# A change to a kernel

A Trainium2 kernel in Tile. Each change is traced through the code before it is run; then its result is given, and at the end why.

## The inputs

From the reference program:

~~~python
D_MODEL = 1024
BATCH = 1
SEQ = 256
DEPTH = 2
CTX_LEN = 256
GRID_W = 64
NORM_EPS = 1e-6
GDN_HEADS = 8
GDN_HEAD_DIM = 128
GDN_WIDTH = GDN_HEADS * GDN_HEAD_DIM
GDN_CHUNK = 64
QKV_CONV = 5
CMLP_GROUPS = 4
CMLP_CHUNK = 128
CMLP_WIDTH = 512
CMLP_GROUP_DIM = CMLP_WIDTH // CMLP_GROUPS
POOL_WINDOWS = (2, 4, 8, 16)
POOL_GROUPS = 4
POOL_WIDTH = 512
POOL_GROUP_DIM = POOL_WIDTH // POOL_GROUPS
N_BRANCH = 3
IN_SIZES = (GDN_WIDTH, GDN_WIDTH, GDN_WIDTH, GDN_WIDTH, 2 * GDN_HEADS, 2 * GDN_HEADS,
            CMLP_WIDTH, CMLP_WIDTH, POOL_WIDTH, N_BRANCH * D_MODEL)
IN_COLS = sum(IN_SIZES)
N_EXPERTS = 16
EXPERT_FF = 1024
EC_CAPACITY = 2
kernel_name = 'hybrid_gdn_cmlp_pool_ecmoe_dit'
~~~

The reference program's inputs, by name, type and shape:

~~~text
x: float32 [1, 256, 1024]
c: float32 [1, 1024]
ctx: float32 [1, 256, 1024]
c_ctx: float32 [1024]
w_ada: float32 [2, 1024, 6144]
b_ada: float32 [2, 6144]
norm1_w: float32 [2, 1024]
norm2_w: float32 [2, 1024]
w_in: float32 [2, 1024, 8736]
qkv_conv_w: float32 [2, 5, 3072]
gdn_a_log: float32 [2, 2, 8]
gdn_dt_bias: float32 [2, 2, 8]
gdn_norm_w: float32 [2, 128]
cmlp_ln_w: float32 [2, 512]
cmlp_ln_b: float32 [2, 512]
cmlp_w_s: float32 [2, 4, 128, 128]
cmlp_b_s: float32 [2, 4, 128]
pool_w: float32 [2, 4, 128, 128]
pool_scale: float32 [2, 512]
w_br_a: float32 [2, 1024, 1024]
w_br_b: float32 [2, 512, 1024]
w_br_c: float32 [2, 512, 1024]
w_out: float32 [2, 1024, 1024]
w_router: float32 [2, 1024, 16]
w_gate: float32 [2, 16, 1024, 1024]
w_up: float32 [2, 16, 1024, 1024]
w_down: float32 [2, 16, 1024, 1024]
final_norm_w: float32 [1024]
~~~

## The kernel

This version passes the check below. Parts that the changes do not touch are left out, as marked.

~~~python
import numpy as np
import concourse.bass as bass
from concourse import mybir
F32 = mybir.dt.float32
F32R = mybir.dt.float32r
U32 = mybir.dt.uint32
I32 = mybir.dt.int32
AF = mybir.ActivationFunctionType
ALU = mybir.AluOpType
AX = mybir.AxisListType
PSUM = bass.MemoryType.PSUM
DRAM = bass.MemoryType.DRAM
D = 1024
EPS = 1e-6
NH = 8
WINDOWS = (2, 4, 8, 16)
NE = 16
CAP = 32
BIG = 1e30
COL_Q, COL_K, COL_V, COL_Z = 0, 1024, 2048, 3072
COL_AB = 4096
COL_U, COL_VG, COL_P = 4128, 4640, 5152
COL_G = 5664
LEVELS = (1, 2, 4, 8, 16)
C_ID, C_ONE, C_CUM, C_NB, C_NM, C_IC, C_PX, C_IOTA, C_PCOL = 0, 128, 256, 512, 768, 1088, 1120, 1632, 1888
C_LEN = 1890
# ... lines 27 to 51 left out
        same = (r // (2 * b)) == (q // (2 * b))
# ... lines 53 to 62 left out
def _col_tiles(w):
    l, k, c = w.shape
    t = w.reshape(l, k // 512, 4, 128, c // 256, 256).transpose(0, 4, 1, 3, 2, 5)
    return np.ascontiguousarray(t).reshape(l, c // 256, k // 512, 128, 1024)
def _in_tiles(w):
    l = w.shape[0]
    ab = w[:, :, COL_AB:COL_AB + 32].reshape(l, 8, 128, 32).transpose(0, 2, 1, 3)
    return _col_tiles(np.concatenate([w[:, :, :COL_AB], w[:, :, COL_AB + 32:]], axis=2)), np.ascontiguousarray(ab)
def _ada_tiles(w):
    l = w.shape[0]
    t = w.reshape(l, 8, 128, 3, 2, 1024).transpose(0, 3, 4, 1, 2, 5)
    first = w[:, :, 0:2048].reshape(l, 8, 128, 2, 2, 512).transpose(0, 4, 1, 2, 3, 5).reshape(l, 2, 8, 128, 1024)
    return np.ascontiguousarray(np.concatenate([first[:, None], t[:, 1:]], axis=1))
def _expert_tiles(w):
    l, e = w.shape[:2]
    return np.ascontiguousarray(w.reshape(l, e, 4, 2, 128, D).transpose(0, 1, 2, 4, 3, 5)).reshape(l, e, 4, 128, 2 * D)
# ... lines 79 to 108 left out
PAGE = 2048
PAGES = 25
UNIT = 32
class Tl:
    def __init__(s, prog, shape, dt, space, name, lim):
        s.prog, s.shape, s.dt, s.space, s.name, s.lim = prog, list(shape), dt, space, name, lim
        n = 1
        for d in shape[1:]:
            n *= d
        s.n = n
        s.size = -(-n // UNIT) * UNIT
        s.addr, s.alive, s.left, s.first, s.last = None, False, 0, None, None
        s.writes, s.reads, s.pe = [], [], None
# ... lines 122 to 137 left out
class Page:
    def __init__(s, i, dt, cls=None):
        s.i, s.dt, s.cls, s.tile = i, dt, cls, None
    def real(s, prog):
        if s.tile is None:
            s.tile = prog.pool.tile([128, PAGE], s.dt, tag=f"page{s.i}", bufs=1, name=f"page{s.i}")
        return s.tile
class View:
    def __init__(s, tile, chain=()):
        s.tile, s.chain = tile, chain
    def __getitem__(s, i):
        return View(s.tile, s.chain + ((0, i),))
    def rearrange(s, pat, /, **kw):
        return View(s.tile, s.chain + ((1, pat, kw),))
    def bitcast(s, dt):
        return View(s.tile, s.chain + ((2, dt),))
    def to_broadcast(s, sh):
        return View(s.tile, s.chain + ((3, sh),))
    def rows(s, off, dims):
        return View(s.tile, s.chain + ((4, off, dims),))
    def ap(s, addr):
# ... lines 159 to 171 left out
    def real(s):
        return s.ap(s.tile.addr)
# ... lines 174 to 176 left out
    def __init__(s, prog, eng):
        s.prog, s.eng = prog, eng
    def __getattr__(s, fn):
        return lambda *a, **k: s.prog.record(s.eng, fn, a, k)
# ... lines 181 to 197 left out
class Prog:
    def __init__(s, nc, pool, banks, limits):
        s.nc, s.pool, s.banks = nc, pool, banks
        s.probe = Page(0, F32).real(s)
        s.ops, s.bias, s.gate, s.win, s.limits = [], 0, 0, limits["window"], limits
        s.tensor, s.vector, s.scalar, s.gpsimd = (Eng(s, (e,)) for e in ("pe", "dve", "act", "pool"))
        s.sync = Eng(s, ("dma",))
        s.ad = Eng(s, ("act", "dve"))
        s.av = Eng(s, ("act", "dve"))
    def tile(s, shape, dt=F32, name="", lim=None):
        return View(Tl(s, shape, dt, "sbuf", name, lim))
    def bank(s, name="", lim="ps"):
        return View(Tl(s, [128, 512], F32, "psum", name, lim))
    def dram(s, ap, name=""):
        t = Tl(s, list(ap.shape), F32, "dram", name, None)
        t.addr = ap
        return View(t)
# ... lines 215 to 218 left out
        op.succ, op.tiles, op.deps = [], {}, set()
# ... lines 220 to 269 left out
        def free(ap):
            n = 1
            for d in tuple(ap.shape)[1:]:
                n *= d
            return n
        def views():
            for v in list(op.a) + list(op.k.values()):
                if not isinstance(v, View) and hasattr(v, "shape") and hasattr(v, "ap"):
                    yield v
# ... lines 279 to 307 left out
    def order(s):
# ... lines 309 to 311 left out
        N = len(ops)
# ... lines 313 to 321 left out
        use = lambda t: ([("ps", 1)] if t.space == "psum" else [("sb", t.size)]) + (
            [(t.lim, 1)] if t.lim in s.limits else [])
        tiles = []
# ... lines 325 to 404 left out
        def release(t):
            t.alive = False
            for r, z in use(t):
                prof[r][front[0]:t.last + 1] -= z
            give(t, t.addr)
# ... lines 410 to 421 left out
        same = {"pe": 0.0, "act": 155.0, "dve": 130.0, "pool": 105.0, "dma": 1000.0}
# ... lines 423 to 427 left out
        def backlog(o, x):
            return sum(ops[y[1]].cost[o] for y in ready[o] if y < x and len(ops[y[1]].eng) == 1 and not started[y[1]])
# ... lines 430 to 539 left out
    def emit(s, out):
        eng = {"pe": s.nc.tensor, "act": s.nc.scalar, "dve": s.nc.vector, "pool": s.nc.gpsimd, "dma": s.nc.sync}
        r = lambda v: v.real() if isinstance(v, View) else v
        for op in out:
            a, k, fn = [r(v) for v in op.a], {n: r(v) for n, v in op.k.items()}, op.fn
            if fn == "copy":
                fn = "tensor_copy"
                if op.on == "act":
                    a, fn = a + [AF.Copy], "activation"
            if fn == "scale":
                if op.on == "act":
                    fn, a, k = "activation", a[:2] + [AF.Copy], dict(scale=a[2])
                else:
                    fn, a, k = "tensor_scalar", a + [None], dict(op0=ALU.mult)
            if fn == "affine":
                if op.on == "act":
                    fn, a, k = "activation", a[:2] + [AF.Identity], dict(scale=a[2], bias=a[3])
                else:
                    fn, k = "tensor_scalar", dict(op0=ALU.mult, op1=ALU.add)
            op.inst = getattr(eng[op.on], fn)(*a, **k)
ROOMY = 8
CREDIT, REFILL, START = 320.0, 256 / 3700.0, 250.0
XAT = (3, 7)
CALLS = (-3, -1)
EAT = 8
EARLY = 2
FIRST = -600
SPLIT = (0, 0)
LAST = (1, 0)
GATE = 3
LATE = 300
ORDER = ((), (0,1), (2,3), ())
FILL = (1,)
TURNS = ("bsbspbsbsbpbpbpb", "sspssp")
ROOM = dict(w=0, wa=0)
EVERY = (0.7, 1.0)
NY = 1
WIN = (2000, 1200, 5000)
class Mix:
    def __init__(s, l, k, full):
        s.l, s.k, s.full = l, k, full
        s.off, s.qoff = 256 * k, 256 * k if l == 0 else 0
        s.ya = [None] * 4
class Net:
    def __init__(s, tc, t, out, dbg=None):
        s.tc, s.t, s.out = tc, t, out
    def act(s, out, in_, func, **kw):
        s.nc.scalar.activation(out, in_, func, **kw)
    def tt(s, out, a, b, op, eng=None):
        (eng or s.nc.vector).tensor_tensor(out, a, b, op=op)
    def mm(s, out, lhsT, rhs, start, stop, chk=True):
        s.nc.tensor.matmul(out, lhsT, rhs, start=start, stop=stop, skip_group_check=not chk)
    def bc_rows(s, ap, off, dims):
        if isinstance(ap, View):
            return ap.rows(off, dims)
        return bass.AP(tensor=ap.tensor, offset=ap.offset + off, ap=[[0, 128]] + dims)
    def mod_rows(s, l, k, c):
        return s.modd[l][c // 2].rows((64 * (c % 2) + k) * 512, [[32 * 512, 2], [1, 512]])
    def bank(s, name):
        return s.p.bank(name)
    def rsqrt(s, out, x, shape):
        V = s.nc.vector
        y = s.p.tile([128] + shape, F32, name="rq")
        p = s.p.tile([128] + shape, F32, name="rq")
        V.tensor_scalar(out.bitcast(I32), x.bitcast(I32), -0.5, float(0x5f3759df), op0=ALU.mult, op1=ALU.add)
        for _ in range(2):
            s.tt(y, out, out, ALU.mult)
            s.tt(y, y, x, ALU.mult)
            V.tensor_scalar(p, y, 0.375, -1.25, op0=ALU.mult, op1=ALU.add)
            s.tt(p, p, y, ALU.mult)
            V.scalar_tensor_tensor(out, p, 1.875, out, op0=ALU.add, op1=ALU.mult)
    def rms_scale(s, out, ss):
        v = s.p.tile([128, 2], F32, name="rm")
        s.nc.vector.tensor_scalar(v, ss, 1.0 / D, EPS, op0=ALU.mult, op1=ALU.add)
        s.rsqrt(out, v, [2])
    def run(s):
        tc, t = s.tc, s.t
        limits = dict(w=3, hi=4, wa=4, wi=16, we=18, fill=0.94, window=800, spare=0, clock=4096 / 1.2, share=0.5, room=ROOM)
        with tc.tile_pool(name="sb", bufs=1) as sb, tc.tile_pool(name="ps", bufs=1, space=PSUM) as ps, \
                tc.tile_pool(name="dram", bufs=1, space=DRAM) as dp, tc.manual_schedule():
            banks = [ps.tile([128, 512], F32, name=f"bank{i}") for i in range(8)]
            s.p = s.nc = Prog(tc.nc, sb, banks, limits)
            s.modd = [[s.p.dram(dp.tile([128, 512], F32, name=f"mod{l}{g}")) for g in range(3)] for l in range(2)]
            s.rowsd = [[s.p.dram(dp.tile([48, 256], F32, name=f"rows{l}{k}")) for k in range(2)] for l in range(2)]
            s.record()
            s.p.emit(s.p.order())
    def record(s):
        nc, t, p = s.nc, s.t, s.p
        craw = p.tile([128, 8, 2], F32, name="craw")
        nc.sync.dma_start(craw, t["cs"])
        s.cst = p.tile([128, C_LEN], F32, name="cst")
        nc.sync.dma_start(s.cst[:, 0:C_CUM], t["cst"][:, 0:C_CUM])
        c = s.cst
        s.ident = c[:, C_ID:C_ID + 128]
# ... lines 634 to 639 left out
        s.iota = c[:, C_IOTA:C_IOTA + 256]
        s.pcol = c[:, C_PCOL:C_PCOL + 2]
        s.cs32 = p.tile([128, 8, 32], F32, name="cs32")
        nc.vector.memset(s.cs32, 0.0)
        cth = p.tile([128, 8, 2], F32, name="cth")
        s.act(cth, craw, AF.Tanh, scale=0.5)
        nc.vector.tensor_scalar(cth, cth, 0.5, 0.5, op0=ALU.mult, op1=ALU.add)
        s.tt(s.cs32[:, :, 0:2], cth, craw, ALU.mult)
        s.sel4 = p.tile([4, 4, 32], F32, name="sel4")
        nc.vector.tensor_copy(s.sel4, s.ident[0:4, 0:4, None].to_broadcast([4, 4, 32]))
        s.xs = [None, None]
        s.rows = [t["ctx"], t["x"]]
        s.xin = [p.tile([128, 2, D], F32, name="xin") for _ in range(2)]
        s.small = {}
        for n, sh in (("n1", [128, 2, 8]), ("conv", [128, 2, 24, 5]), ("psc", [128, 2, 4]), ("wr", [128, 2, 8, 16]),
                      ("alog", [128, 2, 16]), ("dtb", [128, 2, 16]), ("gnw", [128, 2])):
            s.small[n] = p.tile(sh, F32, name="sm_" + n)
        nc.sync.dma_start(s.small["n1"], t["n1"])
        s.A1 = p.tile([128, 2, 2, 8], F32, name="A1")
        s.B1 = p.tile([128, 2, 2, 8], F32, name="B1")
        s.later, s.calls, s.halves, s.shT, s.shw = [], 0, 0, {}, {}
        s.selA = p.tile([128, 2, 2], F32, name="selA")
        i4 = s.ident.rearrange("p (h a r) -> p h a r", h=2, a=2)
        s.tt(s.selA, i4[:, 0, :, 0:2], i4[:, 1, :, 0:2], ALU.add)
        for n, _ in enumerate(s.ada_in(0)):
            if n == EAT:
                s.mark = len(p.ops)
            if n in XAT:
                k = XAT.index(n)
                nc.sync.dma_start(s.xin[k], s.rows[k].rearrange("(t p) d -> p t d", p=128))
        p.bias = LATE
        nc.sync.dma_start(s.cst[:, C_CUM:C_LEN], t["cst"][:, C_CUM:C_LEN])
        for n in ("conv", "psc", "wr", "gnw"):
            nc.sync.dma_start(s.small[n], t[n])
        for n, w in (("alog", 16), ("dtb", 16)):
            nc.sync.dma_start(s.small[n], s.bc_rows(t[n], 0, [[w, 2], [1, w]]))
        p.bias = 0
        s.wr = p.tile([128, 2, 8, 32], F32, name="wr32")
        nc.gpsimd.memset(s.wr, 0.0)
        nc.vector.tensor_copy(s.wr[:, :, :, 0:16], s.small["wr"])
        nc.vector.tensor_scalar(s.small["gnw"], s.small["gnw"], 0.5, None, op0=ALU.mult)
        for l in range(2):
            s.layer(l)
    def pump(s, every):
        s.calls += every
        while s.later and s.calls >= 1:
            s.calls -= 1
            win, s.p.win = s.p.win, 10 ** 9
            if next(s.later[0], None) is None:
                s.later.pop(0)
            s.p.win = win
    def flush(s):
        while s.later:
            s.pump(1)
    def layer(s, l):
# ... lines 695 to 697 left out
        ms = (c, x)
        p.win = WIN[0]
        s.hh = [p.tile([128, 2, 512], F32R, name="hh") for _ in range(4)]
        s.hl = [p.tile([128, 2, 512], F32R, name="hl") for _ in range(4)]
        if l == 0:
            hs = [s.norm_T(m, *s.norm(m)) for m in ms]
        else:
            ns = [s.norm(m) for m in ms]
            hs = [s.norm_T(m, *a) for m, a in zip(ms, ns)]
        for m, h32 in zip(ms, hs):
            s.start(m, h32)
        s.later.append(s.ada(l, ((1, (0, 1)), (2, (0,) if LAST[l] else (0, 1)))))
        if l == 0:
            s.later.append(s.ada_in(1))
        s.every, s.calls = EVERY[l], CALLS[l]
        s.gdn(l, ms, s.side(l, ms))
        s.flush()
        r = s.moe_start(l, (0, 1) if l == 0 else (1,))
# ... lines 716 to 727 left out
    def ada(s, l, parts):
        nc, t = s.nc, s.t
        for g, halves in parts:
            ps = s.bank("ada")
            js = [j for a in halves for j in (2 * a, 2 * a + 1)]
            for k2 in range(4):
                ws = {}
                for kt in (2 * k2, 2 * k2 + 1):
                    for a in halves:
                        w = s.p.tile([128, 2, 512], F32, name="wada", lim="wa")
                        nc.sync.dma_start(w.rearrange("p a b -> p (a b)"), t["w_ada"][l, g, a, kt])
                        ws[kt, a] = w
                if k2 == 0:
                    b = s.p.tile([4, 512], F32, name="bada")
                    nc.sync.dma_start(b, t["b_ada"][l, g * 2048:g * 2048 + 2048].rearrange("(j c) -> j c", j=4))
                    for j in js:
                        s.mm(ps[32 * j:32 * j + 32, :], s.sel4[:, j, :], b, True, False)
                for kt in (2 * k2, 2 * k2 + 1):
                    for j in js:
                        s.mm(ps[32 * j:32 * j + 32, :], s.cs32[:, kt, :], ws[kt, j // 2][:, j % 2, :], False, kt == 7)
                yield 1
                yield 1
            mr = s.p.tile([128, 512], F32, name="mr")
            r = slice(32 * js[0], 32 * js[-1] + 32)
            s.p.av.copy(mr[r, :], ps[r, :])
            nc.sync.dma_start(s.modd[l][g][r, :], mr[r, :])
            if g == 1:
                s.shift(l, mr)
    def shift(s, l, mr):
# ... lines 757 to 761 left out
        s.shT[l] = s.p.tile([128, 2, 8], F32, name="shT")
# ... lines 763 to 768 left out
        part = s.p.tile([128, 2], F32, name="shp")
# ... lines 770 to 773 left out
        s.shw[l] = s.p.tile([128, 2, 16], F32, name="shw")
        nc.vector.tensor_copy(s.shw[l], out[:, 0:64].rearrange("p (r e) -> p r e", r=2)[:, :, 0:16])
    def ada_in(s, l):
        nc, t = s.nc, s.t
        for hf in range(2):
            ps = s.bank("ada")
            for kt in range(8):
                w = s.p.tile([128, 2, 512], F32, name="wada", lim="wi" if l == 0 else "wa")
                nc.sync.dma_start(w.rearrange("p a b -> p (a b)"), t["w_ada"][l, 0, hf, kt])
                if kt == 0:
                    b = s.p.tile([2, 512], F32, name="bada")
# ... lines 785 to 791 left out
            mr = s.p.tile([128, 512], F32, name="mr")
# ... lines 793 to 802 left out
    def wsplit(s, src):
# ... lines 804 to 808 left out
        w = s.p.tile([128, 4, 256], F32, name="w", lim="w")
        nc.sync.dma_start(w.rearrange("p k c -> p (k c)"), src)
        hl = s.p.tile([128, 2, 4, 256], F32R, name="hl", lim="hi")
# ... lines 812 to 817 left out
        s.p.bias = 0
        return hi, lo
    def block(s, x, kt):
        return x[kt] if len(x[0].tile.shape) == 2 else x[kt // 2][:, kt % 2, :]
    def proj(s, src, rng, xh=None, xl=None):
# ... lines 823 to 833 left out
        for u in range(n // 256):
            ps = s.bank("pj")
            v, bl = (ps[:, None, :], (u,)) if n == 512 else (ps.rearrange("p (b c) -> p b c", b=2), (0, 1))
            ops = [(b, 4 * kh + k, k, a, wt, xt) for kh, a in order for b in bl for k in range(4)
                   for wt, xt in ((w[kh][0], xh), (w[kh][0], xl), (w[kh][1], xh))]
            for z, (b, kt, k, a, wt, xt) in enumerate(ops):
                s.mm(v[:, b - bl[0], a[0]:a[1]], wt[:, k, 128 * b:128 * b + 128],
                     s.block(xt, kt)[:, rng.start + a[0]:rng.start + a[1]], z == 0, z == len(ops) - 1, chk=False)
            units.append((v, slice(bl[0], bl[-1] + 1)))
        return units
    def proj_tok(s, src, offs, xh=None, xl=None):
# ... lines 845 to 848 left out
        for o in offs:
            v = s.bank("pj").rearrange("p (b c) -> p b c", b=2)
            ops = [(i, 4 * kh + k, k, wt, xt) for kh, (hi, lo) in enumerate(w) for i in range(2) for k in range(4)
                   for wt, xt in ((hi, xh), (hi, xl), (lo, xh))]
            for z, (i, kt, k, wt, xt) in enumerate(ops):
                s.mm(v[:, i, :], xt[kt // 2][:, kt % 2, o + 128 * i:o + 128 * i + 128], wt[:, k, :], z == 0,
                     z == len(ops) - 1, chk=False)
            out.append(v)
        return out
    def start(s, m, h32):
        m.cl = s.p.tile([128, 2, 8, 16], F32, name="cl")
        s.decays(m.l, m.k, h32, m.cl)
    def gdn(s, l, ms, side):
        p = s.p
        Y, X = [], []
        for r in range(NY):
            Y.append(p.tile([128, 2, 8, 128], F32, name="Y"))
            s.nc.gpsimd.memset(Y[r], 0.0)
            X.append(p.tile([128, 2, 8, 32], F32, name="X64"))
            s.nc.gpsimd.memset(X[r], 0.0)
        full = [m for m in ms if m.full]
        qkv, zs = {}, {}
        def keys():
            for j in range(4):
                qkv[j] = {}
                yield from s.heads_in(l, j, ms, qkv[j])
                for z in ORDER[j]:
                    zs[z] = s.heads_z(l, z, full)
                    yield 1
        import itertools
        work = itertools.chain(keys(), side)
        take = lambda n: [next(work, None) for _ in range(n)]
        take(3)
        sol = {}
        for _ in s.heads_solve(ms, 0, qkv[0], Y[0], X[0], sol):
            take(FILL[0])
        for j in range(4):
            p.win = WIN[1]
            o, now, sol = {}, sol, {}
            while j < 3 and len(qkv.get(j + 1, ())) < len(ms):
                take(1)
            scan = s.scans(ms, j, qkv[j], now, o)
            solve = s.heads_solve(ms, j + 1, qkv[j + 1], Y[(j + 1) % NY], X[(j + 1) % NY], sol) if j < 3 else iter(())
            for c in TURNS[j > 2]:
                if c == "p":
                    take(1)
                else:
                    next(scan if c == "s" else solve, None)
            for g in (scan, solve):
                for _ in g:
                    pass
            while j not in zs:
                take(1)
            for i, m in enumerate(full):
                s.heads_out(m, j, o[m.k], qkv[j][m.k][4], zs[j][i])
        p.win = WIN[2]
        for _ in work:
            pass
    def norm(s, m):
        nc, l, k = s.nc, m.l, m.k
        x = s.xin[k] if l == 0 else s.p.tile([128, 2, D], F32, name="xin")
        ss = s.p.tile([128, 2], F32, name="ss")
        xr = x if l == 0 else s.xs[k]
        h32 = s.p.tile([128, 8, 256], F32, name="h32")
        n = 1 if l == 0 else 2
        part = ss[:, :, None] if n == 1 else s.p.tile([128, 2, n], F32, name="ssh")
        w = D // n
        for i in range(2):
            for h in range(n):
                s.act(h32.rearrange("p a b -> p (a b)")[:, 1024 * i + w * h:1024 * i + w * h + w], xr[:, i, w * h:w * h + w],
                      AF.Square, accum_out=part[:, i, h:h + 1])
        if n > 1:
            nc.vector.reduce_sum(ss, part, axis=AX.X)
        rs = s.p.tile([128, 2], F32, name="rstd")
        s.rms_scale(rs, ss)
        return x, xr, h32, rs
    def norm_T(s, m, x, xr, h32, rs):
        nc, l, k = s.nc, m.l, m.k
        for i in range(2):
            s.p.ad.scale(x[:, i, :], xr[:, i, :], rs[:, i:i + 1])
        ts = slice(m.off, m.off + 256)
        for kk in range(4):
            ps = s.bank("hT").rearrange("p (a b) -> p a b", a=2)
            for a in range(2):
                for i in range(2):
                    kt = 2 * kk + a
                    nc.tensor.transpose(ps[:, a, 128 * i:128 * i + 128], x[:, i, 128 * kt:128 * kt + 128], s.ident)
            for a in range(2):
                kt = 2 * kk + a
                s.p.ad.affine(h32[:, kt, :], ps[:, a, :], s.A1[:, l, k, kt:kt + 1], s.B1[:, l, k, kt:kt + 1])
            s.p.av.copy(s.hh[kk][:, :, ts], h32[:, 2 * kk:2 * kk + 2, :])
            s.tt(s.hl[kk][:, :, ts], h32[:, 2 * kk:2 * kk + 2, :], s.hh[kk].bitcast(F32)[:, :, ts], ALU.subtract,
                 nc.vector)
        return h32
    def decays(s, l, k, h32, cl):
        nc = s.nc
        V = nc.vector
        w = s.p.tile([128, 8, 32], F32, name="wab")
# ... lines 947 to 949 left out
        T = lambda n: s.p.tile([128, 2, 16], F32, name=n)
# ... lines 951 to 977 left out
        ea = s.p.tile([128, 16], F32, name="ea")
        s.act(ea, s.small["alog"][:, l, :], AF.Exp)
        V.tensor_scalar(ea, ea, -1.0, None, op0=ALU.mult)
        g = s.p.tile([128, 2, 16], F32, name="g")
# ... lines 982 to 1000 left out
        rw = s.p.tile([128, 256], F32, name="rw")
        V.tensor_copy(rw[0:48, :], tp[0:48, 0:256])
        nc.sync.dma_start(s.rowsd[l][k], rw[0:48, :])
    def cols32(s, name, ws, xs):
        ps = s.bank(name + "g")
        for r in range(2):
            for g in range(4):
                s.mm(ps[32 * g:32 * g + 32, 0:256], ws[4 * r + g], xs[4 * r + g], r == 0, r == 1)
        part = s.p.tile([128, 256], F32, name=name + "p")
        s.p.av.copy(part, ps[:, 0:256])
        out = s.bank(name)
        for i in range(2):
            s.mm(out[:, 32 * i:32 * i + 32], part[:, 128 * i:128 * i + 128], s.identc, True, True)
        return out
    def conv_silu(s, l, units, blk, out):
        cw = s.small["conv"]
        eng = s.nc.vector
        for v, bs in units:
            nb, n = (bs.stop - bs.start, out.tile.shape[2])
            raw = s.p.tile([128, nb, n], F32, name="raw")
            s.act(raw, v, AF.Copy)
            for b in range(nb):
                st = lambda a: a.rearrange("p (s t) -> p s t", t=256)
                acc, c, x = s.p.tile([128, n], F32, name="acc"), cw[:, l, blk + bs.start + b, :], st(raw[:, b, :])
# ... lines 1025 to 1033 left out
    def to_tokens(s, src, off, name):
        ps = s.bank(name).rearrange("p (t h c) -> p t h c", t=2, h=2)
        for i in range(2):
            for h in range(2):
                s.nc.tensor.transpose(ps[:, i, h, :], src[:, h, off + 128 * i:off + 128 * i + 128], s.ident)
        return ps
    def norms(s, src, n):
        S = n // 256
        q2 = s.p.tile([128, 2, n], F32, name="q2")
# ... lines 1043 to 1049 left out
        part = s.p.tile([128, 128 * S], F32, name="ssp")
# ... lines 1051 to 1054 left out
        out = s.p.tile([128, S, 2, 2], F32, name="ssq")
# ... lines 1056 to 1058 left out
    def win(s, l, first, block):
        return s.t["w_in"][l, (first - 32 * (first > COL_AB)) // 256 + block]
    def heads_in(s, l, j, ms, out):
# ... lines 1062 to 1064 left out
        kf = s.p.tile([128, 2, 512], F32, name="kf")
# ... lines 1066 to 1068 left out
        vf = s.p.tile([128, 2, 512], F32, name="vf")
        s.conv_silu(l, s.proj(col(COL_V), al), 16 + 2 * j, vf)
        vts = []
        for m in ms:
            vts.append(s.p.tile([128, 2, 2, 128], F32, name="vt"))
            s.act(vts[-1], s.to_tokens(vf, m.off, "vp"), AF.Copy)
        yield 1
        qT = s.p.tile([128, 2, qs.stop - qs.start], F32, name="qT")
        s.conv_silu(l, s.proj(col(COL_Q), qs), 2 * j, qT)
        sq = s.norms(qT, qs.stop - qs.start)
# ... lines 1079 to 1081 left out
    def keys(s, m, kf):
        nc = s.nc
        kp = s.to_tokens(kf, m.off, "kp")
        ss = s.p.tile([128, 2, 2], F32, name="ssk")
        for i in range(2):
            for h in range(2):
                sq = s.p.tile([128, 128], F32, name="sq")
                s.act(sq, kp[:, i, h, :], AF.Square, accum_out=ss[:, i, h:h + 1])
        rk = s.p.tile([128, 2, 2], F32, name="rk")
        nc.vector.tensor_scalar(ss, ss, 4.0 * EPS, None, op0=ALU.add)
        s.rsqrt(rk, ss, [2, 2])
        kt = s.p.tile([128, 2, 2, 128], F32, name="kt")
        for i in range(2):
            for h in range(2):
                s.p.ad.scale(kt[:, i, h, :], kp[:, i, h, :], rk[:, i, h:h + 1])
        kps = s.bank("kTp").rearrange("p (h c) -> p h c", h=2)
        for i in range(2):
            for h in range(2):
                nc.tensor.transpose(kps[:, h, 128 * i:128 * i + 128], kt[:, i, h, :], s.ident)
        kT = s.p.tile([128, 2, 256], F32, name="kT")
        s.act(kT, kps, AF.Copy)
        return kt, kT
    def scans(s, ms, j, qkv, sol, o):
        S = None
        for m in ms:
            box = []
            for _ in s.heads_scan(m, j, qkv[m.k], sol[m.k], S, box):
                yield 1
            o[m.k], S = box
    def heads_solve(s, ms, j, qkv, Y, XF, out):
        MT = [s.p.tile([128, 8, 128], F32, name="MT") for d in range(2)]
        part = {}
        for z, m in enumerate(ms):
            part[m.k] = s.products(m, j, qkv[m.k], [a[:, 4 * z:4 * z + 4, :] for a in MT])
            yield 1
        yield from s.inverse(MT, Y, XF)
        out.update({m.k: (Y[:, :, 4 * z:4 * z + 4, :],) + part[m.k] for z, m in enumerate(ms)})
    def products(s, m, j, qkv, MT):
        nc, l, k, full, cl = s.nc, m.l, m.k, m.full, m.cl
        B4 = [128, 2, 2, 128]
        kt, kT, vt, qT, _ = qkv
        col = s.col(cl, j)
        attn = qt = None
        if full:
            attn = s.p.tile([128, 2, 2, 2, 128], F32, name="attn")
            qt = s.p.tile([128, 2, 2, 2, 128], F32, name="qt")
        for i in range(2):
            ts = slice(128 * i, 128 * i + 128)
            E, Eb = s.p.tile(B4, F32, name="E"), s.p.tile(B4, F32, name="Eb")
# ... lines 1131 to 1149 left out
        return attn, qt
    def col(s, cl, j):
        return lambda i, kind: cl[:, i, kind, 4 * j:4 * j + 4].rearrange("p (d h) -> p d h", d=2)
    def heads_scan(s, m, j, qkv, sol, S, out):
        nc, k, full, cl = s.nc, m.k, m.full, m.cl
        V = nc.vector
        B4 = [128, 2, 2, 128]
        kt, kT, vt, _, _ = qkv
# ... lines 1158 to 1160 left out
        if full:
            o = s.p.tile(B4, F32, name="o")
        for n in range(2):
            vb = s.p.tile(B4, F32, name="vb")
            kd = s.p.tile(B4, F32, name="kd")
# ... lines 1166 to 1186 left out
            vn = s.p.tile(B4, F32, name="vn")
# ... lines 1188 to 1207 left out
            S2 = s.p.tile(B4, F32, name="S")
# ... lines 1209 to 1217 left out
            S = S2
            yield 1
        out += [o, S]
    def heads_z(s, l, j, ms):
        B4 = [128, 2, 2, 128]
        out = []
        for zv in s.proj_tok(s.win(l, COL_Z, j), [m.off for m in ms]):
            zv = zv.rearrange("p t (h c) -> p t h c", h=2)
            zs = s.p.tile(B4, F32, name="zs")
            s.act(zs, zv, AF.Tanh, scale=0.5)
            s.nc.vector.scalar_tensor_tensor(zs, zs, 1.0, zv, op0=ALU.add, op1=ALU.mult)
            out.append(zs)
        return out
    def heads_out(s, m, j, o, sq4, zs):
        nc = s.nc
        V = nc.vector
        B4 = [128, 2, 2, 128]
        so = s.p.tile([128, 2, 2], F32, name="so")
        for i in range(2):
            for h in range(2):
                s.act(s.p.tile([128, 128], F32, name="osq"), o[:, i, h, :], AF.Square, accum_out=so[:, i, h:h + 1])
        V.scalar_tensor_tensor(so, so, 1.0 / 128, sq4, op0=ALU.mult, op1=ALU.add)
        ro = s.p.tile([128, 2, 2], F32, name="ro")
# ... lines 1241 to 1244 left out
        yp = s.bank("yp").rearrange("p (h c) -> p h c", h=2)
# ... lines 1246 to 1248 left out
        m.ya[j] = s.p.tile([128, 2, 256], F32, name="ya")
        s.act(m.ya[j], yp, AF.Copy, scale=s.small["gnw"][:, m.l:m.l + 1])
    def inverse(s, MT, Y, XF):
        nc = s.nc
        V = nc.vector
        C4 = [128, 2, 8, 32]
        Q = [slice(32 * q, 32 * q + 32) for q in range(4)]
        flat = lambda a: a.rearrange("p d u c -> p (d u c)")
        units = [(d, u) for d in range(2) for u in range(8)]
        def c4(name):
            return s.bank(name).rearrange("p (d u c) -> p d u c", d=2, u=8)
        YT = s.p.tile(C4, F32, name="Yc")
# ... lines 1261 to 1266 left out
        X = s.p.tile(C4, F32, name="Xc")
        V.transpose(flat(X), flat(YT))
        for lv in range(1, 5):
# ... lines 1270 to 1273 left out
            Pn = s.p.tile(C4, F32, name="Pn")
# ... lines 1275 to 1279 left out
            X2 = s.p.tile(C4, F32, name="Xc")
            s.tt(flat(X2), flat(X), flat(qq), ALU.add)
            X = X2
            YT = s.p.tile(C4, F32, name="Yc")
# ... lines 1284 to 1295 left out
        Pn = s.p.tile([128, 8, 32], F32, name="P32")
# ... lines 1297 to 1302 left out
        yc = s.p.tile([128, 8, 32], F32, name="Y32")
# ... lines 1304 to 1311 left out
        H = (slice(0, 64), slice(64, 128))
# ... lines 1313 to 1316 left out
        Pn = s.p.tile([128, 8, 64], F32, name="P64")
# ... lines 1318 to 1325 left out
    def chunk_mlp(s, l, ms, rng, yb):
        nc, t = s.nc, s.t
        V = nc.vector
        lnw = s.p.tile([128, 512], F32, name="lnw")
        nc.sync.dma_start(lnw, s.bc_rows(t["lnw"], 512 * l, [[1, 512]]))
        lnb = s.p.tile([128, 512], F32, name="lnb")
        nc.sync.dma_start(lnb, s.bc_rows(t["lnb"], 512 * l, [[1, 512]]))
        wsb = s.p.tile([128, 4, 128], F32, name="wsb")
        nc.sync.dma_start(wsb, t["ws"][:, l])
        bsb = s.p.tile([128, 512], F32, name="bsb")
        nc.sync.dma_start(bsb, s.bc_rows(t["bs"], 512 * l, [[1, 512]]))
        vgs = [s.p.tile([128, 2, 512], F32, name="vg") for m in ms]
# ... lines 1338 to 1341 left out
        for vg in vgs:
            mv = s.p.tile([128, 2, 2], F32, name="mv")
            for i in range(2):
                bn = s.p.tile([128, 6], F32, name="bn")
                V.bn_stats(bn, vg[:, i, :])
                V.bn_aggr(mv[:, i, :], bn)
            rs = s.p.tile([128, 2], F32, name="lnr")
            ve = s.p.tile([128, 2], F32, name="ve")
# ... lines 1350 to 1355 left out
        for c in range(2):
            ug = s.p.tile([128, 2, rng.stop - rng.start], F32, name="ug")
# ... lines 1358 to 1360 left out
            for z, vg in enumerate(vgs):
# ... lines 1362 to 1366 left out
                mx = s.p.tile([128, 2, 2, 128], F32, name="mx")
# ... lines 1368 to 1371 left out
    def pooling(s, l, ms, yc):
        nc, t = s.nc, s.t
        pwb = s.p.tile([128, 4, 128], F32, name="pwb")
        nc.sync.dma_start(pwb, t["pw"][:, l])
        pts = [s.p.tile([128, 2, 512], F32, name="pt") for m in ms]
# ... lines 1377 to 1380 left out
        for z, (m, p) in enumerate(zip(ms, pts)):
            for c in range(2):
                if m.k == 0:
                    pm = s.p.tile([128, 2, 2, 256], F32, name="pm")
# ... lines 1385 to 1395 left out
                pl = s.p.tile([128, 2, 256], F32, name="pl")
# ... lines 1397 to 1402 left out
    def split_x(s, src, name):
        hi, lo = [], []
        if src[0].tile.n > 512:
            src = [x[:, b, :] for x in src for b in range(2)]
        for x in src:
            sh = [128, 512] if x.tile.n > 512 else list(x.tile.shape)
            hi.append(s.p.tile(sh, F32R, name=name + "h"))
            lo.append(s.p.tile(sh, F32R, name=name + "l"))
            s.p.av.copy(hi[-1], x)
            s.tt(lo[-1], x, hi[-1].bitcast(F32), ALU.subtract)
        return hi, lo
    def side(s, l, ms):
        t, V = s.t, s.nc.vector
        ms = [m for m in ms if m.full]
# ... lines 1417 to 1420 left out
        new = lambda name: s.p.tile([128, 2, n], F32, name=name)
# ... lines 1422 to 1448 left out
    def merge(s, m):
        l, k, nc, t = m.l, m.k, s.nc, s.t
        V = nc.vector
        if s.xs[k] is None:
            s.xs[k] = s.p.tile([128, 2, D], F32, name="xs")
            nc.sync.dma_start(s.xs[k], s.rows[k].rearrange("(t p) d -> p t d", p=128))
        x = s.xs[k]
        row = lambda name, ap: (lambda r: (nc.sync.dma_start(r, ap), r)[1])(s.p.tile([128, D], F32, name=name))
# ... lines 1457 to 1460 left out
        m.h = s.p.tile([128, 2, D], F32, name="h2")
        m.ss = s.p.tile([128, 2, 4], F32, name="ss2")
# ... lines 1463 to 1465 left out
        for c in range(4):
# ... lines 1467 to 1469 left out
            y = s.p.tile([128, 2, 256], F32, name="mgs")
# ... lines 1471 to 1473 left out
        for c in range(4):
# ... lines 1475 to 1478 left out
            tm = s.p.tile([128, 2, 256], F32, name="tm")
            s.tt(tm, v, g1[:, None, cs].to_broadcast([128, 2, 256]), ALU.mult)
            s.tt(x[:, :, cs], x[:, :, cs], tm, ALU.add)
            sq = s.p.tile([128, 2, 256], F32, name="sq2")
# ... lines 1483 to 1485 left out
            if c == 2:
                s.act(s.p.tile([128, 1], F32, name="warm"), m.ss[:, 0, 0:1], AF.Exp, scale=0.0)
            hT = s.p.tile([128, 2, 256], F32, name="h2T")
# ... lines 1489 to 1495 left out
    def route(s, m, XT, so):
        nc, t, l, k, h = s.nc, s.t, m.l, m.k, m.h
        V, G = nc.vector, nc.gpsimd
        if True:
            ss = s.p.tile([128, 2], F32, name="ss3")
            V.reduce_sum(ss, m.ss, axis=AX.X)
            rs = s.p.tile([128, 2], F32, name="rs2")
            s.rms_scale(rs, ss)
            lp = s.cols32("lg", [s.wr[:, l, kt, :] for kt in range(8)], [m.hT[kt // 2][:, kt % 2, :] for kt in range(8)])
            lg = s.p.tile([128, 2, 16], F32, name="lgs")
            for i in range(2):
                V.scalar_tensor_tensor(lg[:, i, :], lp[:, 32 * i:32 * i + 16], rs[:, i:i + 1], s.shw[l][:, k, :], op0=ALU.mult, op1=ALU.add)
            hh = [s.p.tile([128, D], F32R, name="h2h") for _ in range(2)]
            hl = [s.p.tile([128, D], F32R, name="h2l") for _ in range(2)]
            mx = s.p.tile([128, 2], F32, name="mx")
            V.reduce_max(mx, lg, axis=AX.X)
            V.tensor_scalar(mx, mx, -1.0, None, op0=ALU.mult)
            af = s.p.tile([128, 2, 16], F32, name="af")
            sm = s.p.tile([128, 2], F32, name="sm")
# ... lines 1515 to 1521 left out
            aT = s.p.tile([16, 2, 256], F32, name="aT")
            V.tensor_copy(aT[:, 0, :], tp[0:16, 0:256])
            tw = s.p.tile([16, CAP], F32, name="tw")
            ti = s.p.tile([16, CAP], U32, name="ti")
# ... lines 1526 to 1532 left out
            tf = s.p.tile([16, CAP], F32, name="tf")
            V.tensor_copy(tf, ti)
            for i in range(2):
                for z in range(2):
                    e = slice(512 * z, 512 * z + 512)
                    s.act(h[:, i, e], h[:, i, e], AF.Copy, scale=rs[:, i:i + 1])
                    s.act(hh[i][:, e], h[:, i, e], AF.Copy)
                    s.tt(hl[i][:, e], h[:, i, e], hh[i][:, e].bitcast(F32), ALU.subtract, G)
            bd = s.p.tile([16, NE, CAP], F32R, name="bd")
            s.tt(bd, tf[:, None, :].to_broadcast([16, NE, CAP]),
                 s.ident[0:16, 0:16, None].to_broadcast([16, NE, CAP]), ALU.mult)
            onesr = s.p.tile([16, 128], F32R, name="onesr")
            s.p.win = 60
# ... lines 1546 to 1549 left out
            P = s.p.tile([128, 2, NE * CAP], F32R, name="P")
            for i in range(2):
                V.tensor_scalar(P[:, i, :], ip, s.pcol[:, i:i + 1], None, op0=ALU.is_equal)
            cp = s.bank("colT")
            for q in range(4):
                r = slice(32 * q, 32 * q + 32)
                s.mm(cp[r, 0:4], tf, s.ident[0:16, q:16:4], True, True)
                s.mm(cp[r, 4:8], tw, s.ident[0:16, q:16:4], True, True)
            ct = s.p.tile([128, 8], F32, name="ct")
            s.act(ct, cp[:, 0:8], AF.Copy)
            PT = s.p.tile([128, 4, 256], F32, name=f"PT{k}")
            for g in range(4):
                G.tensor_scalar(PT[:, g, :], s.iota, ct[:, g:g + 1], ct[:, 4 + g:5 + g], op0=ALU.is_equal, op1=ALU.mult)
            for kt in range(8):
                xp = s.bank("xg")
                ks = slice(128 * kt, 128 * kt + 128)
                for i in range(2):
                    s.mm(xp, hh[i][:, ks], P[:, i, :], i == 0, False)
                    s.mm(xp, hl[i][:, ks], P[:, i, :], False, i == 1)
                xv = xp.rearrange("p (e c) -> p e c", e=NE)
                sh = s.shT[l][:, k, kt:kt + 1]
                if kt % 2:
                    s.act(XT[kt][:, :, so:so + CAP], xv, AF.Identity, bias=sh)
                else:
                    V.tensor_scalar(XT[kt][:, :, so:so + CAP], xv, sh, None, op0=ALU.add)
        return PT
    def moe_start(s, l, streams):
        n = len(streams)
        XT = [s.p.tile([128, NE, CAP * n], F32, name="XT") for _ in range(8)]
        return dict(l=l, streams=streams, XT=XT, PT=[], g2=[])
    def moe_route(s, r, m):
        l, k = m.l, m.k
        r["PT"].append(s.route(m, r["XT"], CAP * len(r["PT"])))
    def moe(s, r):
        nc, t = s.nc, s.t
        l, streams, XT, PT, g2 = r["l"], r["streams"], r["XT"], r["PT"], r["g2"]
        n = len(streams)
        ns = CAP * n
        xs = [s.xs[k] for k in streams]
        last = l == 1
        for k in streams:
            g = s.p.tile([128, D], F32, name=f"g2{k}")
            s.nc.sync.dma_start(g, s.mod_rows(l, k, 5))
            g2.append(g)
        for e in range(NE):
            s.expert(l, e, n, ns, XT, g2)
            if e % 4 == 3:
                for z, k in enumerate(streams):
                    for i in range(2):
                        for dh in range(2):
                            ds = slice(512 * dh, 512 * dh + 512)
                            cb = s.bank("cmb")
                            s.mm(cb, PT[z][:, e // 4, 128 * i:128 * i + 128], s.yst[z][:, ds], True, True)
                            s.tt(xs[z][:, i, ds], xs[z][:, i, ds], cb, ALU.add)
        if last:
            s.final(xs[0])
    def final(s, x):
        nc = s.nc
        fw = s.p.tile([128, D], F32, name="fw")
        nc.sync.dma_start(fw, s.bc_rows(s.t["fnw"], 0, [[1, D]]))
        o = s.p.tile([128, 2, D], F32, name="fo")
        sq = s.p.tile([128, 2, D], F32, name="sq2")
        ss = s.p.tile([128, 2, 2], F32, name="ssf")
        for i in range(2):
            for h in range(2):
                cs = slice(512 * h, 512 * h + 512)
                s.act(sq[:, i, cs], x[:, i, cs], AF.Square, accum_out=ss[:, i, h:h + 1])
                s.tt(o[:, i, cs], x[:, i, cs], fw[:, cs], ALU.mult, nc.gpsimd)
        s2 = s.p.tile([128, 2], F32, name="ssf")
        nc.vector.reduce_sum(s2, ss, axis=AX.X)
        rs = s.p.tile([128, 2], F32, name="rsf")
        s.rms_scale(rs, s2)
        for i in range(2):
            s.p.ad.scale(o[:, i, :], o[:, i, :], rs[:, i:i + 1])
            nc.sync.dma_start(s.out[128 * i:128 * i + 128, :], o[:, i, :])
    def wexp(s, src):
        w = s.p.tile([128, 2, D], F32, name="we", lim="we")
        s.nc.sync.dma_start(w.rearrange("p k c -> p (k c)"), src)
        return w
    def expert(s, l, e, n, ns, XT, g2):
        nc, t = s.nc, s.t
        V = nc.vector
        if e % 4 == 0:
            s.yst = [s.p.tile([128, D], F32, name="yst") for z in range(n)]
        wg, wu, wd = t["w_gate"][l, e], t["w_up"][l, e], t["w_down"][l, e]
        hid = s.p.tile([128, 512], F32, name="hid")
        sg = s.p.tile([128, 512], F32, name="sg")
        if n == 2:
            ga, up = s.bank("ga"), s.bank("up")
        else:
            ga = up = s.bank("gu")
        for kk in range(4):
            a = s.wexp(wg[kk])
            b = s.wexp(wu[kk])
            s.p.bias = FIRST if e == 0 else 0
            for q in range(2):
                kt = 2 * kk + q
                for z, (w, ps) in enumerate(((a, ga), (b, up))):
                    for hf in range(2):
                        r = 64 * hf if n == 2 else 64 * z + 32 * hf
                        s.mm(ps[r:r + ns, :], XT[kt][:, e, :], w[:, q, 512 * hf:512 * hf + 512], kt == 0, kt == 7)
            s.p.bias = 0
        r = slice(0, 128) if n == 2 else slice(64, 128)
        s.act(sg[r], ga[0:r.stop - r.start], AF.Silu)
        s.tt(hid[r], sg[r], up[r], ALU.mult)
        m = r.stop - r.start
        tp = s.bank("hT")[:, 0:4 * m].rearrange("p (c m) -> p c m", c=4)
        for c in range(4):
            nc.tensor.transpose(tp[:, c, :], hid[r, 128 * c:128 * c + 128], s.ident[r, r])
        hT = s.p.tile([128, 4, 2, ns], F32, name="hT")
        V.tensor_copy(hT.rearrange("p c h s -> p c (h s)"), tp)
        yp = s.bank("yp")
        nq = 2 if n == 2 else 4
        w = D // nq
        for kk in range(4):
            a = s.wexp(wd[kk])
            for q in range(2):
                ft = 2 * kk + q
                for dq in range(nq):
                    s.mm(yp[ns * dq:ns * dq + ns, 0:w], hT[:, ft % 4, ft // 4, :], a[:, q, w * dq:w * dq + w],
                         ft == 0, ft == 7)
        ro = 32 * (e % 4)
        for z in range(n):
            for dq in range(nq):
                r, cs = slice(ns * dq + 32 * z, ns * dq + 32 * z + 32), slice(w * dq, w * dq + w)
                s.tt(s.yst[z][ro:ro + 32, cs], yp[r, 0:w], g2[z][r, cs], ALU.mult)
def build(tc, t, out):
    Net(tc, t, out).run()
def kernel(**inputs):
    import concourse.bacc as _bacc
    import concourse.tile as _tile
    from concourse.bass_utils import run_bass_kernel_spmd as _run
    nc = _bacc.Bacc("TRN2", target_bir_lowering=False, num_devices=1)
    arrays, t = {}, {}
    for name, a in _layouts(inputs).items():
        arrays[f"in_{name}_dram"] = a
        t[name] = nc.dram_tensor(f"in_{name}_dram", a.shape, mybir.dt.from_np(a.dtype), kind="ExternalInput").ap()
    out = nc.dram_tensor("out_0_dram", (256, D), F32, kind="ExternalOutput").ap()
# ... lines 1688 to 1692 left out
~~~

## The check

Each version is built for the chip and then run in the instruction-level simulator with its race detector on. The run must end, and the outputs must be finite and agree with the reference within bounds. A version can fail by a data race, a semaphore race, a deadlock, NaN or inf, wrong values, a read of memory that it has not written, or a refusal by the build. The simulator fills memory that was never written with NaN and refuses most reads of bytes that still belong to an earlier tile. Tile gives a tile its slot at its first write; tiles of one tag take their slots in the order in which the code first writes them, while other ready work may be reordered; a deadlock over slots is found when the kernel is built.

## Change 1, to the kernel above

~~~diff
--- before.py
+++ after.py
@@ -567,6 +567,8 @@
 SPLIT = (0, 0)
 LAST = (1, 0)
 GATE = 3
+AHEAD = (0, 2)
+ORDERZ = ((0,), (1, 0))
 LATE = 300
 ORDER = ((), (0,1), (2,3), ())
 FILL = (1,)
@@ -702,9 +704,9 @@
         if l == 0:
             hs = [s.norm_T(m, *s.norm(m)) for m in ms]
         else:
-            ns = [s.norm(m) for m in ms]
-            hs = [s.norm_T(m, *a) for m, a in zip(ms, ns)]
-        for m, h32 in zip(ms, hs):
+            ns = [s.norm(m) for m in (x, c)]
+            hs = [s.norm_T(m, *a) for m, a in zip((x, c), ns)]
+        for m, h32 in zip(ms if l == 0 else (x, c), hs):
             s.start(m, h32)
         s.later.append(s.ada(l, ((1, (0, 1)), (2, (0,) if LAST[l] else (0, 1)))))
         if l == 0:
@@ -876,6 +878,7 @@
                     zs[z] = s.heads_z(l, z, full)
                     yield 1
         import itertools
+        ahead = [next(side) for _ in range(AHEAD[l])]
         work = itertools.chain(keys(), side)
         take = lambda n: [next(work, None) for _ in range(n)]
         take(3)
@@ -1572,7 +1575,19 @@
                     s.act(XT[kt][:, :, so:so + CAP], xv, AF.Identity, bias=sh)
                 else:
                     V.tensor_scalar(XT[kt][:, :, so:so + CAP], xv, sh, None, op0=ALU.add)
-        return PT
+            PL = None
+            if l == 0:
+                return PT, PL
+            cl = s.bank("colL")
+            for q in range(4):
+                r = slice(32 * q, 32 * q + 32)
+                s.mm(cl[r, 0:1], tf, s.ident[0:16, NE - 1:NE], True, True)
+                s.mm(cl[r, 1:2], tw, s.ident[0:16, NE - 1:NE], True, True)
+            c2 = s.p.tile([128, 2], F32, name="ct2")
+            s.act(c2, cl[:, 0:2], AF.Copy)
+            PL = s.p.tile([128, 256], F32, name=f"PL{k}")
+            G.tensor_scalar(PL, s.iota, c2[:, 0:1], c2[:, 1:2], op0=ALU.is_equal, op1=ALU.mult)
+        return PT, PL
     def moe_start(s, l, streams):
         n = len(streams)
         XT = [s.p.tile([128, NE, CAP * n], F32, name="XT") for _ in range(8)]
@@ -1591,42 +1606,67 @@
             g = s.p.tile([128, D], F32, name=f"g2{k}")
             s.nc.sync.dma_start(g, s.mod_rows(l, k, 5))
             g2.append(g)
+        nq = 2 if n == 2 else 4
+        w = D // nq
+        g2l = None
+        if last:
+            g2l = s.p.tile([128, w], F32, name="g2l")
+            for dq in range(nq):
+                q = slice(ns * dq, ns * dq + ns)
+                s.act(g2l[q, :], g2[0][q, w * dq:w * dq + w], AF.Copy)
+        zs = ORDERZ[n - 1]
+        parts = [(i, dh) for i in range(2) for dh in range(2)]
+        ds = lambda dh: slice(512 * dh, 512 * dh + 512)
+        fin = None
         for e in range(NE):
-            s.expert(l, e, n, ns, XT, g2)
-            if e % 4 == 3:
-                for z, k in enumerate(streams):
-                    for i in range(2):
-                        for dh in range(2):
-                            ds = slice(512 * dh, 512 * dh + 512)
-                            cb = s.bank("cmb")
-                            s.mm(cb, PT[z][:, e // 4, 128 * i:128 * i + 128], s.yst[z][:, ds], True, True)
-                            s.tt(xs[z][:, i, ds], xs[z][:, i, ds], cb, ALU.add)
+            if e == NE - 1 and last:
+                fin = {}
+                for i, dh in parts:
+                    cb = fin[i, dh] = s.bank("fin")
+                    s.mm(cb, s.ident, xs[0][:, i, ds(dh)], True, False, chk=False)
+                    s.mm(cb, PT[0][0][0:96, 3, 128 * i:128 * i + 128], s.yst[0][0:96, ds(dh)], False, False, chk=False)
+            yl = s.expert(l, e, n, ns, XT, g2, g2l)
+            if e % 4 == 3 and not (last and e == NE - 1):
+                s.combine(xs, PT, zs, e // 4, 128)
         if last:
-            s.final(xs[0])
-    def final(s, x):
+            for i, dh in parts:
+                for h in range(2):
+                    r = slice(64 * dh + 32 * h, 64 * dh + 32 * h + 32)
+                    s.mm(fin[i, dh][:, 256 * h:256 * h + 256], PT[0][1][r, 128 * i:128 * i + 128], yl[r, :], False, True, chk=False)
+            s.final(fin)
+    def combine(s, xs, PT, zs, g, rows):
+        for z in zs:
+            s.p.bias = 60 * (z == 0 and len(zs) == 2 and g == 3)
+            for i in range(2):
+                for dh in range(2):
+                    d = slice(512 * dh, 512 * dh + 512)
+                    cb = s.bank("cmb")
+                    s.mm(cb, PT[z][0][0:rows, g, 128 * i:128 * i + 128], s.yst[z][0:rows, d], True, True)
+                    s.tt(xs[z][:, i, d], xs[z][:, i, d], cb, ALU.add)
+        s.p.bias = 0
+    def final(s, fin):
         nc = s.nc
         fw = s.p.tile([128, D], F32, name="fw")
         nc.sync.dma_start(fw, s.bc_rows(s.t["fnw"], 0, [[1, D]]))
         o = s.p.tile([128, 2, D], F32, name="fo")
-        sq = s.p.tile([128, 2, D], F32, name="sq2")
         ss = s.p.tile([128, 2, 2], F32, name="ssf")
-        for i in range(2):
-            for h in range(2):
-                cs = slice(512 * h, 512 * h + 512)
-                s.act(sq[:, i, cs], x[:, i, cs], AF.Square, accum_out=ss[:, i, h:h + 1])
-                s.tt(o[:, i, cs], x[:, i, cs], fw[:, cs], ALU.mult, nc.gpsimd)
+        for (i, h), x in fin.items():
+            cs = slice(512 * h, 512 * h + 512)
+            s.act(s.p.tile([128, 512], F32, name="sqf"), x, AF.Square, accum_out=ss[:, i, h:h + 1])
+            s.tt(o[:, i, cs], x, fw[:, cs], ALU.mult)
         s2 = s.p.tile([128, 2], F32, name="ssf")
         nc.vector.reduce_sum(s2, ss, axis=AX.X)
         rs = s.p.tile([128, 2], F32, name="rsf")
         s.rms_scale(rs, s2)
+        nc.vector.tensor_scalar(o[:, 0, :], o[:, 0, :], rs[:, 0:1], None, op0=ALU.mult)
+        s.act(o[:, 1, :], o[:, 1, :], AF.Copy, scale=rs[:, 1:2])
         for i in range(2):
-            s.p.ad.scale(o[:, i, :], o[:, i, :], rs[:, i:i + 1])
             nc.sync.dma_start(s.out[128 * i:128 * i + 128, :], o[:, i, :])
     def wexp(s, src):
         w = s.p.tile([128, 2, D], F32, name="we", lim="we")
         s.nc.sync.dma_start(w.rearrange("p k c -> p (k c)"), src)
         return w
-    def expert(s, l, e, n, ns, XT, g2):
+    def expert(s, l, e, n, ns, XT, g2, g2l):
         nc, t = s.nc, s.t
         V = nc.vector
         if e % 4 == 0:
@@ -1668,6 +1708,10 @@
                 for dq in range(nq):
                     s.mm(yp[ns * dq:ns * dq + ns, 0:w], hT[:, ft % 4, ft // 4, :], a[:, q, w * dq:w * dq + w],
                          ft == 0, ft == 7)
+        if l == 1 and e == NE - 1:
+            yl = s.p.tile([128, w], F32, name="yl")
+            s.tt(yl, yp[:, 0:w], g2l, ALU.mult)
+            return yl
         ro = 32 * (e % 4)
         for z in range(n):
             for dq in range(nq):
~~~

### Trace

1. The diff, hunk by hunk.
- Constants `AHEAD = (0, 2)` and `ORDERZ = ((0,), (1, 0))`.
- `layer`: for l=1, `norm`, `norm_T` and `start` run in the order (x, c).
- `gdn`: `AHEAD[l]` steps of `side` are recorded before `keys()`.
- `route`: returns `(PT, PL)`; for l=1 a new bank `colL`, tiles `ct2` [128,2] and `PL` [128,256].
- `moe`: tile `g2l`, four `fin` banks held across expert 15, new `combine`, and `final` reading PSUM.
- `expert`: for l=1, e=15 it returns `yl` [128,256] instead of writing `yst`.

2. Does the reorder mismatch h32 and stream? For l=1 `hs` is built over `(x, c)` and zipped with `(x, c)`. `norm_T` writes `s.hh[kk][:, :, ts]` with `ts` from `m.off`: x 256:512, c 0:256, disjoint. The pairing holds.

3. Can `side` run two steps early? Its printed inputs `s.hh`, `s.hl` are written before `s.gdn`. `next(side)` needs two yields. The body of `side` is left out, so whether those steps read `m.ya` cannot be shown.

4. Tuple return. `moe_route` appends the tuple and uses only `len(r["PT"])`; `moe` and `combine` index `PT[z][0]` and `PT[0][1]`. For l=0, `zs = ORDERZ[1] = (1, 0)`; for l=1, `ORDERZ[0] = (0,)`. The call of `moe_start` for l=1 passes `(1,)`, so n=1, ns=32, nq=4, w=256. `combine` with rows=128 computes the old sum in a different z order on separate `xs[z]`. `GATE`-related lines at the end of `layer` are left out.

5. `PL` values. `s.mm(cl[r, 0:1], tf, s.ident[0:16, 15:16], True, True)` gives out[m] = tf[15, m], the token index of expert 15 slot m, on partitions 32q..32q+31. The second matmul puts tw[15, m] in column 1. Does the second `start` spoil column 0? The Trainium skill, PSUM — Partial Sum Buffer, states that a first matmul clears the written-bits of the bank on its quadrants but leaves the data. Both are single matmuls, so column 0 survives. All four quadrants are written, so `s.act(c2, cl[:, 0:2], AF.Copy)` reads written bytes. `PL[32q+m, tok] = (iota == idx) * weight`, the same in every quadrant; GpSimd touches SBUF only. The outputs are one fp32 column wide, with K=16 at partition 0, one row tile; `tf`, `tw` and `ident` are plain F32.

6. `g2l` and `yl`. dq=0: `g2l[0:32] <- g2[0][0:32, 0:256]`; dq=3: `g2l[96:128] <- g2[0][96:128, 768:1024]`. All 128 partitions are written. `yp[32dq:32dq+32, 0:256]` covers all partitions, so `yl[32dq+m, c]` is slot m, column 256dq+c, times the gate, the value the old `yst` row held. One PSUM input, one SBUF input: legal on VectorE.

7. The opening `fin` matmuls at e=15. `combine` for g=2 ran at e=11, so `xs[0]` holds groups 0 to 2. `s.mm(cb, s.ident, xs[0][:, i, ds(dh)], True, False)` starts the whole bank on all quadrants. The second adds `PT[0][0][0:96, 3, ...]` against `s.yst[0][0:96]`. In `cp`, quadrant q column g is expert q+4g, so g=3 rows 0:96 are experts 12, 13, 14. `s.yst` was made at e=12 and rows 0:32, 32:64, 64:96 were written at e=12, 13, 14. Rows 96:128 stay unwritten and are not read. K=96 starts at partition 0.

8. Bank count during expert 15: four `fin`, plus `gu`, `hT`, `yp`, is 7 of 8. `s.flush()` has emptied `later` and the last `cmb` banks end at their adds. It fits; the placement code in `order` is left out.

9. The closing matmuls, by hand.
- i=0, dh=0, h=0: r=0:32, `fin[0,0][:, 0:256]`, output columns 0:256, `yl` quadrant 0.
- h=1: r=32:64, `fin[0,0][:, 256:512]`, quadrant 1.
- dh=1: r=64:96 and 96:128 into `fin[0,1]`, columns 512:768 and 768:1024.
- i=1 repeats with `PL` columns 128:256.
Quadrant 2dh+h matches column block 256(2dh+h). All have start False and the bits were set by the identity matmul, so they accumulate. The arithmetic is right.

10. May those two h matmuls share a bank? Operands start at partitions 0 and 32 (or 64 and 96) with K=32, so they are different row tiles of one tiling mode. The output has M=128, so both write all four quadrants of the same bank, 256 columns each. The Trainium skill, TensorE: Matmul & The Clock Gate, states that matmuls in distinct row groups run concurrently, starting a few nanoseconds apart, although they start and end in program order. The Trainium skill, PSUM — Partial Sum Buffer, states that different row tiles cannot access one bank at the same time, that software must synchronise them, and that two such writes into one bank and quadrant raise the collision error; disjoint columns do not help. Is there a closing line? The h=0 and h=1 matmuls are neighbours on TensorE, their columns are disjoint, and no printed instruction on another engine lies between them. Tile gives two TensorE instructions queue order only. `chk=False` sets `skip_group_check`, which adds no wait. `Tl` has a `pe` field used in code that is left out; nothing printed turns it into a wait. The printed passing matmuls into one bank differ by column tile (`ada`, `cols32`, `cp`, `yp`), not row tile. This is an unordered pair of writes to `fin[0,0]`, and it repeats in all four banks.

11. Earlier pair in the same bank: the identity matmul (K=128) and the K=96 matmul both start at row 0 and write the same bytes, in matmul order. The K=96 matmul and h=0 are separated by expert 15, since `yl` passes through VectorE.

12. `final`. ScalarE Square and VectorE multiply both read the same `fin` bank; Tile serialises same-bank pairs of two engines, which closes it. The multiply moved from GpSimd to VectorE, as the PSUM source needs. `ss[:, i, h]` is written for all four keys; `o` is fully written before scaling and both DMAs depend on it.

13. Weighing. Indices and values trace as correct, space fits, and no unwritten read appears in printed lines. The one fault is step 10: back-to-back matmuls from different row tiles into one PSUM bank, met at the end of layer 1 on any schedule keeping them without a wait. Smaller unknowns are the left-out `side`, `order` and `record`. The forecast is a PSUM bank conflict reported as a data race.

Verdict before the run: it fails with a data race (chance of passing: 42 in 100).

### Result

The version failed with a data race.

~~~text
PsumBankConflict: PSUM bank conflict (core 0): PE WRITE(bank0_65) and the earlier PE WRITE(bank0_65) both use PSUM bank 0, partitions 0-31, and nothing orders them: the earlier instruction is PE instruction #13580 and engine PE is only synchronized with PE instructions through #13579. PSUM collision: two Tensor Engine matmuls from different row tiles (stationary operands at SBUF partitions 0 and 32, tiling mode 32x128) write the same PSUM bank quadrant (partitions 0-127 and 0-127) without ordering. The PE array runs different row tiles of one tiling mode concurrently; on trn2 this is NRT error 1004 (PSUM_COLLISION) at 4 or more fp32 columns per matmul and silently wrong sums at 1-2 columns.
Prior Instruction I-19096 :  PE Matmult wait:S[DVE_49]>=2420 out=[dt.float32@bank0_65_set:[[512, 128], [1, 256]]] in=[dt.float32@page14_19094_set:[[2048, 32], [1, 256]], dt.float32@page10_17117_set+256:[[2048, 32], [1, 128]]] start_tensor_calc=False stop_tensor_calc=True tile_size=(32, 128) tile_position=(0, 0) 
Current Instruction I-19097 :  PE Matmult out=[dt.float32@bank0_65_set+256:[[512, 128], [1, 256]]] in=[dt.float32@page14_19094_set+65536:[[2048, 32], [1, 256]], dt.float32@page10_17117_set+65792:[[2048, 32], [1, 128]]] start_tensor_calc=False stop_tensor_calc=True tile_size=(32, 128) tile_position=(32, 0)  update:S[PE_49]+=2
~~~

## Trying a fix

Step 10 found it: I-19096 and I-19097 are the h=0 and h=1 closing matmuls into `bank0_65`, row tiles 0 and 32, PE ordered only through #13579. The repair gives both one 64-row tile, with `PL` zero on the other half's rows.

~~~diff
--- before.py
+++ after.py
@@ -1583,9 +1583,12 @@
                 r = slice(32 * q, 32 * q + 32)
                 s.mm(cl[r, 0:1], tf, s.ident[0:16, NE - 1:NE], True, True)
-                s.mm(cl[r, 1:2], tw, s.ident[0:16, NE - 1:NE], True, True)
-            c2 = s.p.tile([128, 2], F32, name="ct2")
-            s.act(c2, cl[:, 0:2], AF.Copy)
-            PL = s.p.tile([128, 256], F32, name=f"PL{k}")
-            G.tensor_scalar(PL, s.iota, c2[:, 0:1], c2[:, 1:2], op0=ALU.is_equal, op1=ALU.mult)
+                for h2 in range(2):
+                    z = NE - 1 if q % 2 == h2 else NE
+                    s.mm(cl[r, 1 + h2:2 + h2], tw, s.ident[0:16, z:z + 1], True, True)
+            c2 = s.p.tile([128, 3], F32, name="ct2")
+            s.act(c2, cl[:, 0:3], AF.Copy)
+            PL = s.p.tile([128, 2, 256], F32, name=f"PL{k}")
+            for h2 in range(2):
+                G.tensor_scalar(PL[:, h2, :], s.iota, c2[:, 0:1], c2[:, 1 + h2:2 + h2], op0=ALU.is_equal, op1=ALU.mult)
         return PT, PL
     def moe_start(s, l, streams):
@@ -1632,6 +1635,6 @@
             for i, dh in parts:
                 for h in range(2):
-                    r = slice(64 * dh + 32 * h, 64 * dh + 32 * h + 32)
-                    s.mm(fin[i, dh][:, 256 * h:256 * h + 256], PT[0][1][r, 128 * i:128 * i + 128], yl[r, :], False, True, chk=False)
+                    r = slice(64 * dh, 64 * dh + 64)
+                    s.mm(fin[i, dh][:, 256 * h:256 * h + 256], PT[0][1][r, h, 128 * i:128 * i + 128], yl[r, :], False, True, chk=False)
             s.final(fin)
     def combine(s, xs, PT, zs, g, rows):
~~~

Both matmuls of a bank now start at partition 64*dh with K=64, so queue order suffices; row tiles 0 and 64 meet only in different banks. Column 16 of rows 0:16 of `ident` is zero, so the unwanted 32 rows add zero times a finite `yl`. `PL` grows by 256 columns, and left-out placement code must fit that. A fault behind the first stop remains the larger risk. Chance of passing: 84 in 100.

The patched version passed the check.

The pass confirms that one 64-row tile per bank removes the collision, and that the larger `PL` fits; the patched version was not run on a chip. It cures the fault, writes no wait between the two matmuls and keeps what each hunk set out to do. It gives up 32-row tiles: four row tiles become two. It adds four one-column matmuls and a second GpSimd `tensor_scalar`. That `ident` holds zeros in column 16 rests on left-out constants. No printed line needs the same mending.

## Why change 1 failed

The deciding rule is in the message: different row tiles of one tiling mode may not write one bank quadrant without ordering, and the order of the TensorE queue is not enough. Before the change, the matmul in `moe` read all 128 rows of `PT` and `yst`, so it used one row tile. The fault would show on a chip too: the message gives error 1004 at 4 or more fp32 columns per matmul, and these have 256.

The trace in hindsight. Step 10 decided it, on the partition ranges counted in step 9; both hold.

Steps 3, 8 and 10 rested partly on left-out lines (`side`, `order`, the use of the `pe` field of `Tl`). The first result settles that the left-out code put no wait on I-19097, and that the build found room for the banks of step 8. The pass of the patched version adds that the outputs with the `AHEAD` and reorder hunks in place agree with the reference within bounds. The trace named no second fault, and the patched run showed none.

To carry over. When a change adds matmuls whose operands start at different partitions, list each one's row tile, output bank and quadrants; two different row tiles of one tiling mode that write one bank and quadrant can collide unless more than queue order separates them, even on disjoint columns.
